# A change to a kernel

A Trainium2 kernel in raw Bass. Each change is traced through the code before it is run; then its result is given, and at the end why.

## The inputs

From the reference program:

~~~python
D_MODEL = 1024
BATCH = 1
SEQ = 512
DEPTH = 2
GRID_W = 64
CTX_LEN = 256
N_MIXERS = 3
RW_HEAD = 64
RW_HEADS = D_MODEL // RW_HEAD
RW_DECAY_LORA = 64
RW_AAA_LORA = 64
RW_GATE_LORA = 128
AT_HEAD = 128
AT_Q_HEADS = D_MODEL // AT_HEAD
AT_KV_HEADS = 2
Q_BLOCK = 128
ROPE_BASE = 10000.0
NA_HEAD = 64
NA_HEADS = D_MODEL // NA_HEAD
WIN_H = 8
WIN_W = 16
D_FF = -(-8 * D_MODEL // (3 * 256)) * 256
N_RWKV = len(range(0, DEPTH, N_MIXERS))
N_GQA = len(range(1, DEPTH, N_MIXERS))
N_NA = len(range(2, DEPTH, N_MIXERS))
RMS_EPS = 1e-6
LNX_EPS = 64e-5
NORM_EPS = 1e-12
kernel_name = "hybrid_rwkv7_gqa_natten_prefix_dit"
~~~

The reference program's inputs, by name, type and shape:

~~~text
x: float32 [1, 512, 1024]
c: float32 [1, 1024]
ctx: float32 [1, 256, 1024]
c_ctx: float32 [1024]
mod_w: float32 [2, 1024, 6144]
mod_b: float32 [2, 6144]
norm_mix: float32 [2, 1024]
norm_ffn: float32 [2, 1024]
ff_w1: float32 [2, 1024, 2816]
ff_w3: float32 [2, 1024, 2816]
ff_w2: float32 [2, 2816, 1024]
rw_mu: float32 [1, 6, 1024]
rw_wr: float32 [1, 1024, 1024]
rw_wk: float32 [1, 1024, 1024]
rw_wv: float32 [1, 1024, 1024]
rw_wo: float32 [1, 1024, 1024]
rw_w0: float32 [1, 2, 1024]
rw_w1: float32 [1, 2, 1024, 64]
rw_w2: float32 [1, 2, 64, 1024]
rw_a0: float32 [1, 2, 1024]
rw_a1: float32 [1, 2, 1024, 64]
rw_a2: float32 [1, 2, 64, 1024]
rw_g1: float32 [1, 1024, 128]
rw_g2: float32 [1, 128, 1024]
rw_kk: float32 [1, 1024]
rw_ka: float32 [1, 1024]
rw_rk: float32 [1, 16, 64]
rw_lnx_g: float32 [1, 1024]
rw_lnx_b: float32 [1, 1024]
at_wq: float32 [1, 1024, 1024]
at_wk: float32 [1, 1024, 256]
at_wv: float32 [1, 1024, 256]
at_wo: float32 [1, 1024, 1024]
at_gq: float32 [1, 128]
at_gk: float32 [1, 128]
na_wqkv: float32 [0, 1024, 3072]
na_wo: float32 [0, 1024, 1024]
na_gq: float32 [0, 64]
na_gk: float32 [0, 64]
na_rpb: float32 [0, 16, 15, 31]
~~~

## The kernel

This version passes the check below. Parts that the changes do not touch are left out, as marked.

~~~python
from contextlib import ExitStack
import numpy as np
import concourse.bass as bass
from concourse import mybir
F32 = mybir.dt.float32
F32R = mybir.dt.float32r
ALU = mybir.AluOpType
ACT = mybir.ActivationFunctionType
AX = mybir.AxisListType.X
P = 128
D = 1024
CT = D // P
CTX, LAT = 256, 512
TOK = CTX + LAT
SEGS = ((0, CTX), (CTX, LAT))
# ... lines 16 to 34 left out
    def __init__(self, eng, sem):
        self.eng, self.sem, self.off, self.n, self.outer = eng, sem, 0, 0, []
# ... lines 37 to 47 left out
def signal(eng, ins, sem, value):
    ins.then_inc(sem, 1)
    eng.wait_ge(sem, value)
# ... lines 51 to 61 left out
class Core:
    def __init__(self, nc, ctx):
        self.nc, self.ctx, self.count = nc, ctx, 0
    def sb(self, name, shape):
        return self.ctx.enter_context(self.nc.sbuf_tensor(name, shape, F32))
    def sem(self, name):
        return self.ctx.enter_context(self.nc.semaphore(name))
# ... lines 69 to 71 left out
class Modulation:
    def __init__(self, c, ctx, d, name, deep):
        sb = lambda n, s: ctx.enter_context(c.nc.sbuf_tensor(f"{name}_{n}", s, F32))
        sem = lambda n: ctx.enter_context(c.nc.semaphore(f"{name}_{n}"))
        self.c, self.nc, self.deep = c, c.nc, deep
        self.raw = [sb(f"raw{s}", [P, 4, MOD_W]) for s in range(deep)]
        self.row = sb("row", [P, MOD_W])
        self.loaded = [sem(f"loaded{s}") for s in range(deep)]
        self.product, self.copied, self.turned, self.stored = (sem(n) for n in ("product", "row_copied", "turned", "stored"))
        self.src = d["mod_w"].rearrange("l (k p) e -> l p k e", p=P)
        self.first = 0
# ... lines 83 to 87 left out
        l, at = n // (MOD_BLOCKS // 2), n % (MOD_BLOCKS // 2) * MOD_W
# ... lines 89 to 109 left out
    def copy(self, act, n):
        m = n - self.first
        act.wait_ge(self.product, 2 * m + 2)
        need(act, self.turned, m)
        self.nc.scalar.copy(self.row[:], self.bank(m)[:, 0:MOD_W]).then_inc(self.copied, 1)
    def store(self, dve, n):
        m, c = n - self.first, self.c
        dve.wait_ge(self.turned, m + 1)
        mod = c.mod[:].rearrange("p l m r -> p (l m) r")
# ... lines 119 to 121 left out
    def gain(self, dve, l, kind, base, r):
# ... lines 123 to 125 left out
def opening(c, d, a, spilled):
    nc = c.nc
    T = TOK // P
    with ExitStack() as ctx:
        sb = lambda n, s: ctx.enter_context(nc.sbuf_tensor(n, s, F32))
        sem = lambda n: ctx.enter_context(nc.semaphore(n))
        rows = [sb(f"par_rows{n}", [P, P]) for n in range(3)]
        xt, xs, h = sb("xt", [P, T, D]), sb("x_scaled", [P, T, D]), sb("x_channels", [P, CT, TOK])
        squares, std = sb("x_squares", [P, T]), sb("x_std", [P, T])
# ... lines 135 to 139 left out
        squared, rooted, inverted, scaled = (sem(n) for n in ("x_squared", "x_rooted", "x_inverted", "x_was_scaled"))
# ... lines 141 to 161 left out
        with nc.Block() as block:
# ... lines 163 to 233 left out
            def _(dve):
# ... lines 235 to 267 left out
                for r in range(2):
                    mods.gain(v, 0, 0, PNM, r).then_inc(gains, 1)
                dve.wait_ge(gains, 2)
                for k in range(CT):
                    dve.wait_ge(s_turned, k + 1)
                    v.tensor_scalar(a[:, k, CTX + 2:TOK + 2], scaled_bank(k)[1][:, 0:LAT], c.gain[:, 0, 0, 0, k:k + 1],
                                    c.mod[:, 0, k, 0:1], ALU.mult, ALU.add).then_inc(a_lat, 1)
# ... lines 275 to 277 left out
            def _(act):
# ... lines 279 to 282 left out
                for t in range(T):
                    if t in (0, 2):
                        act.wait_ge(x_loaded[t // 2], 16)
                    nc.scalar.activation(xs[:, t, :], xt[:, t, :], ACT.Square, accum_out=squares[:, t:t + 1]).then_inc(squared, 1)
                act.wait_ge(squared, T)
                nc.scalar.activation(std[:], squares[:], ACT.Sqrt, scale=1.0 / D, bias=c.eps[:, 0:1]).then_inc(rooted, 1)
# ... lines 289 to 291 left out
                for k in range(CT):
                    act.wait_ge(s_turned, k + 1)
                    nc.scalar.activation(a[:, k, 1:CTX + 1], scaled_bank(k)[0][:, 0:CTX], ACT.Identity,
                                         scale=c.gain[:, 0, 0, 1, k:k + 1], bias=c.mod[:, 0, k, 1:2]).then_inc(a_ctx, 1)
# ... lines 296 to 361 stand in the diff
        self.nc = c.nc
        self.raw, self.hi, self.lo = sb("raw", F32), sb("hi", F32R), sb("lo", F32R)
        self.loaded, (self.rounded, self.rest, self.product) = c.weight_sems[0:2], c.weight_sems[2:5]
        self.at, self.loads = c.weight_units, c.weight_loads
        c.weight_units, c.weight_loads = c.weight_units + units, [c.weight_loads[s] + loads[s] for s in range(2)]
# ... lines 367 to 376 left out
    def subtract(self, eng, n, s, k_tiles):
        eng.wait_ge(self.rounded, self.at + n + 1)
# ... lines 379 to 381 left out
def three_passes(pe, out, w, x, first, last):
    pe.matmul(out, w[0], x[0], start=first, stop=False)
    pe.matmul(out, w[0], x[1], start=False, stop=False)
    return pe.matmul(out, w[1], x[0], start=False, stop=last)
def rwkv_inputs(c, d, a, xx, hidden, full, dram):
    nc = c.nc
    with ExitStack() as ctx:
        sb = lambda n, s, dt=F32: ctx.enter_context(nc.sbuf_tensor(n, s, dt))
        sem = lambda n: ctx.enter_context(nc.semaphore(n))
        w = SplitWeights(c, ctx, "proj", CT, 3 * (CT + 1), (15, 14))
        mods = Modulation(c, ctx, d, "mod1", 3)
        mods.first = MOD_EARLY
# ... lines 394 to 406 left out
        AHEAD = 6
        def mods_after(u):
            counts = [4 if n % (CT + 1) == CT else 1 for n in range(UNITS - 1)] + [0]
            first = MOD_EARLY + AHEAD + sum(counts[:u])
            return list(range(first, min(first + counts[u], MOD_BLOCKS)))
        class Unit:
            def __init__(self, first, i=0):
                if isinstance(i, int):
                    first, i = first + 2 * i, 0
                self.i, self.n, self.s = i, first + 2 * i, first % 2
                self.loads = first // 2 + i + (1 if first >= (CT, 2 * CT + 1)[self.s] else 0)
                self.first = first
# ... lines 419 to 460 left out
        with nc.Block() as block:
# ... lines 462 to 501 left out
            def _(pe):
                class Pe(Part):
                    eng = pe
                    def product(self, u, q, tile):
# ... lines 506 to 513 left out
                        first = static and tile in (0, CT)
# ... lines 515 to 523 left out
                    def mod(self, n):
# ... lines 525 to 530 left out
            def _(dve):
                v = nc.vector
                class Dve(Part):
                    eng = dve
                    def shift(self, k):
                        v.tensor_tensor(xx[:, k, :], a[:, k, 0:PAD], a[:, k, 2:PAD + 2], ALU.add).then_inc(shifted, 1)
                        dve.wait_ge(shifted, 2 * k + 1)
                        v.scalar_tensor_tensor(xx[:, k, :], xx[:, k, :], 0.5, a[:, k, 1:PAD + 1], ALU.mult, ALU.subtract)\
                            .then_inc(shifted, 1)
                        dve.wait_ge(shifted, 2 * k + 2)
                    def mod(self, n):
# ... lines 542 to 593 left out
            def _(pool):
                class Pool(Part):
                    eng = pool
                    def mix(self, q, k, s):
                        m = CT * q + k
                        pool.wait_ge(mix_rounded, m + 1)
                        signal(pool, nc.gpsimd.tensor_tensor(column(mix_lo[q % 2], k), full[s][:],
                                                             column(mix_hi[q % 2], k).bitcast(F32), ALU.subtract), mix_rest, m + 1)
                schedule(Pool())
# ... lines 603 to 606 left out
    def __init__(self, g):
        self.g, self.t, self.j = g, g // PER_PAIR, g % PER_PAIR
        self.third, self.parity, self.pair = g % 3, g % 2, self.t % 2
        self.lowest = (GROUP * self.j, (0, 8, 4)[self.j])
# ... lines 611 to 615 left out
    def __init__(self):
        self.total, self.number, self.key = {}, {}, {}
# ... lines 618 to 623 left out
def recurrence(c, d, dram, hidden, full):
    nc = c.nc
    with ExitStack() as ctx:
        sb = lambda n, s: ctx.enter_context(nc.sbuf_tensor(n, s, F32))
        sem = lambda n: ctx.enter_context(nc.semaphore(n))
# ... lines 629 to 642 left out
        ident, centre = sb("ident_heads", [P, CH]), sb("centre_heads", [P, CH])
# ... lines 644 to 656 left out
        tables, masks_loaded, stored = sem("head_tables"), sem("masks_loaded"), sem("pair_stored")
# ... lines 658 to 671 left out
        before = lambda e: ep[0][:, :, 0:CH] if e == 0 else ep[1][:, :, 1:]
        through = lambda e: ep[0][:, :, 1:] if e == 0 else ep[1][:, :, 0:CH]
# ... lines 674 to 971 left out
        with nc.Block() as block:
# ... lines 973 to 1201 left out
                    def spread(self, bank, norm):
                        for i in range(TOK // P):
                            for h in range(2):
                                mm = pe.matmul(tokens_of(bank)[half(h), i * P:(i + 1) * P],
                                               norm[:, 2 * i + h:2 * i + h + 1].to_broadcast([P, CH]), c.ident[:],
                                               start=True, stop=True)
                        return mm
# ... lines 1209 to 1246 left out
            def _(dve):
                v = nc.vector
                class Dve(Part):
# ... lines 1250 to 1285 left out
                    def feature(self, t, name):
# ... lines 1287 to 1339 left out
                        elif name == "gated":
                            after(dve, use, t, "gate", "y_bonus")
                            need(dve, stored, 16 * t)
                            ins = v.tensor_tensor(gated[:], y_sb[:], tokens_of(work(use, "side", t, "gate")), ALU.mult)
# ... lines 1344 to 1356 left out
            def _(act):
                a = nc.scalar
                class Act(Part):
# ... lines 1360 to 1386 left out
                    def feature(self, t, name):
# ... lines 1388 to 1397 left out
                        elif name in ("sigmoid0", "sigmoid1", "sigmoid2", "sigmoid3"):
# ... lines 1399 to 1405 left out
                            ins = a.activation(dst[:], tokens_of(work(use, "side", t, name.replace("sigmoid", "map"))), ACT.Sigmoid,
                                               bias=col((PW0, PW0 + CT, PA0, PA0 + CT)[m], t))
# ... lines 1408 to 1428 left out
                        elif name == "y_root":
                            after(act, use, t, "y_sum")
                            ins = a.activation(norm_y[:], work(use, "side", t, "y_sum")[:, 0:2 * (TOK // P)], ACT.Sqrt,
                                               scale=1.0 / CH, bias=c.eps[:, 1:2])
# ... lines 1433 to 1436 left out
            def _(pool):
                g = nc.gpsimd
                class Pool(Part):
                    def diag(self, G):
# ... lines 1441 to 1444 left out
                        for e in range(2):
                            at = G.lowest[e]
                            ins = g.tensor_tensor(diag[G.parity][:, e], ident[:].unsqueeze(1).to_broadcast([P, GROUP, CH]),
# ... lines 1448 to 1463 left out
                    def feature(self, t, name):
# ... lines 1465 to 1467 left out
                        if name in ("b_gate0", "b_gate1"):
                            e = int(name[6])
                            after(pool, use, t, f"key_gate{e}", "kk_scale")
                            ins = g.tensor_tensor(b_in[s][e][:], b_in[s][e][:], kk[:], ALU.mult)
                        elif name in ("k_gate0", "k_gate1"):
                            e = int(name[6])
                            after(pool, use, t, f"key_gate{e}")
                            ins = g.tensor_tensor(k_in[s][e][:], k_in[s][e][:], k_s[s][:], ALU.mult)
                        elif name == "k_sum":
                            after(pool, use, t, "k_gate0", "k_gate1", "kk_sum")
                            ins = g.tensor_tensor(tmp[:], k_in[s][0][:], k_in[s][1][:], ALU.add)
                        elif name in ("r_decay0", "r_decay1"):
# ... lines 1480 to 1484 left out
                            ins = g.tensor_tensor(ar[s][e][:, :, 1, :], chunks(r_s[s]), through(e), ALU.mult)
# ... lines 1486 to 1488 left out
                                g.tensor_copy(ends[s][:, 0, :], ep[0][:, :, CH:CH + 1].rearrange("p n o -> p (n o)"))
                                ins = g.tensor_copy(ends[s][:, 1, :], ep[1][:, :, 0:1].rearrange("p n o -> p (n o)"))
                        ins.then_inc(features["pool"], 1)
# ... lines 1492 to 1498 stand in the diff
    with ExitStack() as ctx:
        w = SplitWeights(c, ctx, name, CT, CT, (CT // 2, CT // 2))
        added = ctx.enter_context(nc.semaphore(f"{name}_added"))
        if from_dram:
            x_hi, x_lo, h_loaded = (ctx.enter_context(nc.semaphore(f"{name}_{n}")) for n in (
                "rhs_rounded", "rhs_rest", "residual_loaded"))
            x_loaded = [ctx.enter_context(nc.semaphore(f"{name}_rhs_loaded{n}")) for n in range(2)]
            whole = ctx.enter_context(nc.sbuf_tensor(f"{name}_rhs", [P, CT, TOK], F32))
        view = weight.rearrange("(k p) e -> p k e", p=P)
        with nc.Block() as block:
            @block.sync
            def _(sp):
                def pair(i):
                    for s in range(2):
                        cols = slice(s * P, s * P + P) if isinstance(i, int) else bass.ds((2 * i + s) * P, P)
                        w.load(sp, 2 * i + s, s, view[:, :, cols])
                        if from_dram and isinstance(i, int):
                            part = slice(4 * s, 4 * s + 4)
                            sp.dma_start(whole[:, part, :], from_dram[0][:, part, :]).then_inc(x_loaded[s], 16)
                    if from_dram and isinstance(i, int):
                        sp.dma_start(h[:], from_dram[1]).then_inc(h_loaded, 16)
                by_two(sp, 0, CT // 2, pair)
            @block.tensor
            def _(pe):
                def pair(i):
                    for s in range(2):
                        n = 2 * i + s
                        pe.wait_ge(w.rest, w.at + n + 1)
# ... lines 1527 to 1534 left out
                        mm.then_inc(w.product, 1)
                by_two(pe, 0, CT // 2, pair)
            @block.scalar
            def _(act):
                def pair(i):
                    for s in range(2):
                        w.round(act, 2 * i + s, s, i, CT)
                        if from_dram and isinstance(i, int):
# ... lines 1543 to 1549 stand in the diff
                    dve.wait_ge(w.product, w.at + m + 1)
                    for q, (at, width) in enumerate(segs):
                        r = 1 if at == 0 else 0
                        gate = c.mod[:, layer, :, r][:, bass.ds(gate_row + m, 1)]
# ... lines 1554 to 1567 left out
                    pair(0)
                    dve.wait_ge(h_loaded, 16)
                    by_two(dve, 1, CT // 2, pair)
                else:
# ... lines 1572 to 1578 stand in the diff
    HT = FT // 2
    UP, UNITS = 2 * HT, 2 * HT + CT
    at0 = segs[0][0]
    with ExitStack() as ctx:
# ... lines 1583 to 1589 stand in the diff
            "activated", "multiplied", "g_rounded", "g_rest", "added"))
        up = [d[n][layer].rearrange("(k p) e -> p k e", p=P) for n in ("ff_w1", "ff_w3")]
        down = d["ff_w2"][layer].rearrange("(k p) e -> p k e", p=P)
        def halves(eng, tile, outputs):
# ... lines 1594 to 1601 left out
        with nc.Block() as block:
            @block.sync
            def _(sp):
                def tile(half, m, parity):
                    col = (half * HT + m) * P
                    cols = slice(col, col + P) if isinstance(m, int) else bass.ds(col, P)
                    for s in range(2):
                        w.load(sp, UNITS * half + 2 * m + s, s, up[s][:, :, cols])
                def outputs(half, j):
                    for s in range(2):
                        col = (2 * j + s) * P
                        cols = slice(col, col + P) if isinstance(j, int) else bass.ds(col, P)
                        w.load(sp, UNITS * half + UP + 2 * j + s, s, down[:, half * HT:(half + 1) * HT, cols])
# ... lines 1615 to 1626 stand in the diff
                                                  (hi[:, k, at:at + width], lo[:, k, at:at + width]),
                                                  k == 0, k == CT - 1)
                        mm.then_inc(w.product, 1)
                def outputs(half, j):
                    for s in range(2):
                        pe.wait_ge(w.rest, w.at + UNITS * half + UP + 2 * j + s + 1)
                        if not isinstance(j, int):
                            pe.wait_ge(added, ns * (CT * half + 2 * j + s - 1))
                        for k in range(HT):
# ... lines 1636 to 1639 left out
                            for q, (at, width) in enumerate(segs):
                                g = slice(at - at0, at - at0 + width)
                                mm = three_passes(pe, c.bank[4 + 2 * s + q][:, 0:width],
                                                  (w.hi[s][:, k, :], w.lo[s][:, k, :]),
# ... lines 1644 to 1649 stand in the diff
                def finish(half, m, parity, s):
                    t = HT * half + m
                    if s == 0:
                        act.wait_ge(w.product, w.at + UNITS * half + 2 * m + 1)
# ... lines 1654 to 1657 left out
                    else:
                        act.wait_ge(multiplied, t + 1)
                        at = bass.ds(m, 1) if not isinstance(m, int) else slice(m, m + 1)
                        signal(act, nc.scalar.copy(g_hi[:, at, :].rearrange("p o t -> p (o t)"), prod[:]),
                               g_rounded, t + 1)
                def tile(half, m, parity):
                    for s in range(2):
# ... lines 1665 to 1679 stand in the diff
                    t = HT * half + m
                    dve.wait_ge(w.product, w.at + UNITS * half + 2 * m + 2)
                    dve.wait_ge(activated, t + 1)
                    for q, (at, width) in enumerate(segs):
                        g = slice(at - at0, at - at0 + width)
                        ins = nc.vector.tensor_tensor(prod[:, g], c.bank[4 * parity + 2 + q][:, 0:width], silu[:, g], ALU.mult)
# ... lines 1686 to 1691 left out
                def add(half, m, s):
                    dve.wait_ge(w.product, w.at + UNITS * half + UP + m + 1)
                    for q, (at, width) in enumerate(segs):
                        r = 1 if at == 0 else 0
                        gate = c.mod[:, layer, :, r][:, bass.ds(40 + m, 1)]
                        signal(dve, nc.vector.scalar_tensor_tensor(
                            h[:, m, at:at + width], c.bank[4 + 2 * s + q][:, 0:width], gate, h[:, m, at:at + width],
                            ALU.mult, ALU.add), added, ns * (CT * half + m) + q + 1)
                def tile(half, m, parity):
                    for s in range(2):
                        w.subtract(dve, UNITS * half + 2 * m + s, s, CT)
# ... lines 1703 to 1710 stand in the diff
                    for s in range(2):
                        w.subtract(dve, UNITS * half + UP + 2 * j + s, s, HT)
                        if not isinstance(j, int):
# ... lines 1714 to 1723 stand in the diff
    with ExitStack() as ctx:
# ... lines 1725 to 1738 stand in the diff
        wk = d["at_wk"][0].rearrange("(k p) e -> p k e", p=P)
        wq = d["at_wq"][0].rearrange("(k p) e -> p k e", p=P)
        def segs_of(n):
            return SEGS if isinstance(n, int) and n < KV_HEADS else SEGS[1:]
        def steps(eng, step, order=None):
# ... lines 1744 to 1753 left out
        with nc.Block() as block:
            @block.sync
            def _(sp):
                sp.dma_start(wv[:], d["at_wv"][0].rearrange("(k p) e -> p k e", p=P)).then_inc(v_loaded, 16)
                for s in range(2):
                    w.load(sp, s, s, wk[:, :, s * P:(s + 1) * P])
                for t, s in ((cos, "k_cos"), (sin, "k_sin"), (swap, "k_swap")):
                    sp.dma_start(t[:], d[s]).then_inc(tables, 16)
                with sp.Fori(0, HEADS // 2) as i:
                    for s in range(2):
                        w.load(sp, 2 * i + s + KV_HEADS, s, wq[:, :, bass.ds((2 * i + s) * P, P)])
# ... lines 1765 to 1782 stand in the diff
                        pe.wait_ge(w.rest, w.at + n + 1)
                        need(pe, copied, n - 1)
                        for kt in range(CT):
# ... lines 1786 to 1789 left out
                        mm.then_inc(w.product, 1)
                    if there(n - 1):
                        pe.wait_ge(squared, n)
# ... lines 1793 to 1796 left out
                        mm.then_inc(summed, 1)
                    if there(n - 2):
                        if isinstance(n, int) and n == KV_HEADS:
                            pe.wait_ge(tables, 48)
                        pe.wait_ge(normed, n - 1)
                        need(pe, rotated, n - 2)
                        for b in range(2):
                            mm = pe.matmul(c.bank[4][half(b), 0:LAT], swap[half(b), half(b)], raw[s][half(b), CTX:TOK],
                                           start=True, stop=True)
                        mm.then_inc(swapped, 1)
# ... lines 1807 to 1820 stand in the diff
                    if there(n - 1):
                        act.wait_ge(summed, n)
                        need(act, normed, n - 1)
                        for at, width in segs_of(n - 1):
                            ins = nc.scalar.activation(std[:, at:at + width], c.bank[5 + (at > 0)][:, 0:width], ACT.Sqrt,
                                                       scale=1.0 / P, bias=c.eps[:, 0:1])
                        ins.then_inc(rooted, 1)
                    if there(n):
                        act.wait_ge(w.product, w.at + n + 1)
                        need(act, rotated, n - 1)
                        need(act, summed, n - 1)
                        for at, width in segs_of(n):
                            ins = nc.scalar.copy(raw[s][:, at:at + width], c.bank[2 * s + (at > 0)][:, 0:width])
                        signal(act, ins, copied, n + 1)
                        at = segs_of(n)[0][0]
                        nc.scalar.activation(sq[s][:, at:], raw[s][:, at:], ACT.Square).then_inc(squared, 1)
# ... lines 1837 to 1844 stand in the diff
                        w.subtract(pool, n + 1, 1 - s, CT)
                steps(pool, step)
            @block.vector
            def _(dve):
                order = Order(dve, order_sem)
                v_ = nc.vector
                def step(n, s, i=None):
# ... lines 1852 to 1865 left out
                    if there(n - 1):
                        at = segs_of(n - 1)[0][0]
                        gain = PGK if at == 0 else PGQ
                        dve.wait_ge(rooted, n)
                        order(v_.reciprocal(std[:, at:], std[:, at:]))
# ... lines 1871 to 1877 stand in the diff
    QT = LAT // P
    T = TOK // P
    HALF = TOK // 2
# ... lines 1881 to 1883 left out
    with ExitStack() as ctx:
        sb = lambda n, s: ctx.enter_context(nc.sbuf_tensor(n, s, F32))
        sem = lambda n: ctx.enter_context(nc.semaphore(n))
# ... lines 1887 to 1889 left out
        scored, maxed, expd, scaled, turned, copied, out_ready, out_rounded, out_rest, order = (
# ... lines 1891 to 1896 left out
        with nc.Block() as block:
# ... lines 1898 to 1938 left out
            def _(act):
# ... lines 1940 to 1944 left out
                def copy(n):
                    h, at = n // QT, n % QT * P
                    act.wait_ge(turned, n + 1)
                    need(act, out_ready, h - 1)
                    signal(act, nc.scalar.copy(pt[h % 2][:, :, at:at + P].rearrange("p (b s) t -> p b s t", b=2),
                                               c.banks[:, 4:6, 0:HALF].rearrange("p b (s t) -> p b s t", t=P)), copied, n + 1)
# ... lines 1951 to 1964 left out
            def _(dve):
                step = Order(dve, order)
                v_ = nc.vector
# ... lines 1968 to 1972 left out
                def scale(n):
                    s = n % 3
                    dve.wait_ge(expd, n + 1)
                    step(v_.reciprocal(rec[:, s:s + 1], den[:, s:s + 1]))
                    signal(dve, v_.tensor_scalar(prob[s][:], prob[s][:], rec[:, s:s + 1], None, ALU.mult), scaled, n + 1)
                def rest(h):
# ... lines 1979 to 1990 left out
def store(c, h, out):
    nc = c.nc
    T = LAT // P
    with ExitStack() as ctx:
        y = ctx.enter_context(nc.sbuf_tensor("y_rows", [P, T, D], F32))
        turned, copied, stored = (ctx.enter_context(nc.semaphore(n)) for n in ("out_turned", "out_turned_copied", "stored"))
        rows = out[0].rearrange("(t p) e -> t p e", p=P)
        with nc.Block() as block:
            @block.tensor
            def _(pe):
                for t in range(T):
                    for q in range(2):
                        n = 2 * t + q
                        if n >= 4:
                            pe.wait_ge(copied, n - 3)
                        for k in range(4):
                            mm = pe.transpose(c.bank[n % 4][:, k * P:(k + 1) * P],
                                              h[:, 4 * q + k, CTX + t * P:CTX + (t + 1) * P], c.ident[:])
                        mm.then_inc(turned, 1)
            @block.vector
            def _(dve):
                for n in range(2 * T):
                    dve.wait_ge(turned, n + 1)
                    nc.vector.tensor_copy(y[:, n // 2, 512 * (n % 2):512 * (n % 2) + 512], c.bank[n % 4][:])\
                        .then_inc(copied, 1)
            @block.sync
            def _(sp):
                for t in range(T):
                    sp.wait_ge(copied, 2 * t + 2)
                    sp.dma_start(rows[t], y[:, t, :]).then_inc(stored, 16)
                sp.wait_ge(stored, 16 * T)
def backbone(nc, d, out):
    with ExitStack() as ctx:
        c = Core(nc, ctx)
        c.banks = ctx.enter_context(nc.psum_tensor("banks", [P, 8, 512], F32))
        c.bank = [c.banks[:, n, :] for n in range(8)]
        c.pair = [c.banks[:, n:n + 2, :].rearrange("p b s -> p (b s)") for n in (4, 6)]
        c.ident, c.ones_head, c.ones = c.sb("ident", [P, P]), c.sb("ones_head", [P, P]), c.sb("ones", [P, P])
        c.fold = c.sb("fold", [P, 2])
        c.par, c.mod, c.gain = c.sb("par", [P, NPAR]), c.sb("mod", [P, 2, 48, 2]), c.sb("gain", [P, 2, 2, 2, CT])
        c.cond, c.eps = c.sb("cond", [P, CT, 32]), c.sb("eps", [P, 2])
        rkv_dram = [nc.dram_tensor(n, [P, CT, TOK], F32, kind="Internal").ap() for n in ("r_all", "k_all", "v_all", "mixed_all")]
# ... lines 2033 to 2041 stand in the diff
        with nc.sbuf_tensor("hidden", [P, 3, TOK], F32) as hidden, nc.sbuf_tensor("mix_full0", [P, PAD], F32) as full0, \
                nc.sbuf_tensor("mix_full1", [P, PAD], F32) as full1:
            full = (full0, full1)
            with nc.sbuf_tensor("shifted", [P, CT, PAD], F32) as xx, nc.sbuf_tensor("normed", [P, CT, PAD + 2], F32) as a:
                opening(c, d, a, spill)
# ... lines 2047 to 2061 stand in the diff
        "rw_ka", "rw_rk", "rw_lnx_g", "rw_lnx_b", "at_wq", "at_wk", "at_wv", "at_wo", "at_gq", "at_gk"]
def shape_tables():
    f = np.float32
    i, j = np.indices((P, P))
# ... lines 2066 to 2103 left out
~~~

## The check

Each version is built for the chip and then run in the instruction-level simulator with its race detector on. The run must end, and the outputs must be finite and agree with the reference within bounds. A version can fail by a data race, a semaphore race, a deadlock, NaN or inf, wrong values, a read of memory that it has not written, or a refusal by the build. The simulator fills memory that was never written with NaN and refuses most reads of bytes that still belong to an earlier tile.

## Change 1, to the kernel above

~~~diff
--- before.py
+++ after.py
@@ -296,66 +296,83 @@
                 for n in (8, 9):
                     mods.copy(act, n)
 class Norm:
-    def __init__(self, c, ctx, name, h, layer, kind, hi, lo, segs):
-        sb = lambda n, s: ctx.enter_context(c.nc.sbuf_tensor(f"{name}_{n}", s, F32))
-        self.c, self.h, self.layer, self.kind, self.hi, self.lo, self.segs = c, h, layer, kind, hi, lo, segs
-        self.std, self.scaled = sb("std", [P, TOK]), sb("scaled", [P, 2, TOK])
-        self.full = sb("full", [P, 2, TOK])
-        (self.squared, self.summed, self.rooted, self.inverted, self.normed, self.written, self.rounded,
+    LATENT, CONTEXT = 4, 5
+    def __init__(self, c, h, layer, kind, hi, lo, segs):
+        self.c, self.nc, self.h, self.layer, self.kind, self.hi, self.lo, self.segs = c, c.nc, h, layer, kind, hi, lo, segs
+        self.at0 = segs[0][0]
+        self.blocks = range(self.at0 // P, TOK // P)
+        self.x, self.pool_sum, self.rows = c.norm_x, c.norm_acc, c.norm_rows
+        (self.squared, self.pooled, self.summed, self.rooted, self.inverted, self.spread_done, self.normed, self.rounded,
          self.rest) = c.norm_sems
-        self.tiles, self.before = CT * c.norms, c.norm_segs
-        c.norms, c.norm_segs = c.norms + 1, c.norm_segs + len(segs)
-        self.number = c.norms
-        self.at0 = segs[0][0]
-        self.banks = {CTX: c.bank[6], 0: c.bank[7]}
+        self.number, self.steps = c.norms, c.norm_steps
+        self.tiles = CT * self.number
+        c.norms, c.norm_steps = c.norms + 1, c.norm_steps + CT * len(segs)
+    def clear(self, pool):
+        self.nc.gpsimd.memset(self.pool_sum[:], 0.0).then_inc(self.pooled, 1)
+    def square(self, act, m, s):
+        act.wait_ge(self.pooled, 7 * self.number + 1 + m)
+        act.activation(self.x[:, s:s + 1, self.at0:], self.h[:, bass.ds(m, 1), self.at0:], ACT.Square).then_inc(self.squared, 1)
+    def accumulate(self, pool, m, s):
+        pool.wait_ge(self.squared, self.tiles + 1 + m)
+        pool.wait_ge(self.pooled, 7 * self.number + 1 + m)
+        pool.tensor_tensor(self.pool_sum[:, self.at0:], self.pool_sum[:, self.at0:], self.x[:, s, self.at0:], ALU.add)\
+            .then_inc(self.pooled, 1)
+    def table(self, act):
+        act.activation(self.rows[:, CT - 1:CT], self.c.eps[:, 0:1], ACT.Sqrt)
+    def last_squares(self, act):
+        for b in range(2):
+            act.activation(self.x[:, b, self.at0:], self.h[:, CT - 2 + b, self.at0:], ACT.Square).then_inc(self.squared, 1)
+    def sums(self, pe):
+        c = self.c
+        pe.wait_ge(self.pooled, 7 * (self.number + 1))
+        for n, i in enumerate(self.blocks):
+            pe.matmul(c.bank[n][:, 0:1], self.pool_sum[:, i * P:(i + 1) * P], c.ones[:, 0:1], start=True, stop=False)
+        for b in range(2):
+            pe.wait_ge(self.squared, self.tiles + CT - 1 + b)
+            for n, i in enumerate(self.blocks):
+                mm = pe.matmul(c.bank[n][:, 0:1], self.x[:, b, i * P:(i + 1) * P], c.ones[:, 0:1], start=False, stop=(b == 1))
+        mm.then_inc(self.summed, 1)
+    def root(self, act):
+        n = len(self.blocks)
+        act.wait_ge(self.summed, self.number + 1)
+        act.activation(self.rows[:, 0:n], self.c.banks[:, 0:n, 0], ACT.Sqrt, scale=1.0 / D, bias=self.c.eps[:, 0:1])\
+            .then_inc(self.rooted, 1)
+    def invert(self, dve):
+        n = len(self.blocks)
+        dve.wait_ge(self.rooted, self.number + 1)
+        dve.reciprocal(self.rows[:, 0:n], self.rows[:, 0:n]).then_inc(self.inverted, 1)
+    def spread(self, pe):
+        pe.wait_ge(self.inverted, self.number + 1)
+        for n, i in enumerate(self.blocks):
+            out = self.spread_of(0 if i < CTX // P else CTX)
+            at = i * P if i < CTX // P else i * P - CTX
+            mm = pe.matmul(out[:, at:at + P], self.rows[:, n:n + 1].to_broadcast([P, P]), self.c.ident[:], start=True, stop=True)
+        mm.then_inc(self.spread_done, 1)
+    def spread_of(self, at):
+        return self.c.bank[self.CONTEXT if at == 0 else self.LATENT]
+    def scale(self, dve, k):
+        dve.wait_ge(self.spread_done, self.number + 1)
+        if k >= 3:
+            dve.wait_ge(self.rest, self.steps + len(self.segs) * (k - 2))
+        for at, n in self.segs:
+            r = 1 if at == 0 else 0
+            dve.scalar_tensor_tensor(self.x[:, k % 3, at:at + n], self.h[:, k, at:at + n],
+                                     self.c.gain[:, self.layer, self.kind, r, k:k + 1], self.spread_of(at)[:, 0:n],
+                                     ALU.mult, ALU.mult).then_inc(self.normed, 1)
+    def shift(self, k, at):
+        return self.c.mod[:, self.layer, 24 * self.kind + k, (1 if at == 0 else 0):(2 if at == 0 else 1)]
+    def high(self, act, k):
+        for q, (at, n) in enumerate(self.segs):
+            act.wait_ge(self.normed, self.steps + len(self.segs) * k + q + 1)
+            act.activation(self.hi[:, k, at:at + n], self.x[:, k % 3, at:at + n], ACT.Identity, bias=self.shift(k, at))\
+                .then_inc(self.rounded, 1)
+    def low(self, dve, k):
+        for q, (at, n) in enumerate(self.segs):
+            dve.wait_ge(self.rounded, self.steps + len(self.segs) * k + q + 1)
+            dve.scalar_tensor_tensor(self.lo[:, k, at:at + n], self.x[:, k % 3, at:at + n], self.shift(k, at),
+                                     self.hi[:, k, at:at + n].bitcast(F32), ALU.add, ALU.subtract).then_inc(self.rest, 1)
     def ready(self, pe, k):
-        pe.wait_ge(self.rest, self.tiles + k + 1)
-    def sums(self, pe):
-        for k in range(CT):
-            pe.wait_ge(self.squared, self.tiles + k + 1)
-            for at, n in self.segs:
-                mm = pe.matmul(self.banks[at][:, 0:n], self.c.ones[:], self.full[:, k % 2, at:at + n],
-                               start=(k == 0), stop=(k == CT - 1))
-            mm.then_inc(self.summed, 1)
-    def squares(self, act):
-        for k in range(CT):
-            if k >= 2:
-                act.wait_ge(self.summed, self.tiles + k - 1)
-            signal(act, act.activation(self.full[:, k % 2, self.at0:], self.h[:, k, self.at0:], ACT.Square),
-                   self.squared, self.tiles + k + 1)
-    def write(self, act):
-        c, ns, at0 = self.c, len(self.segs), self.at0
-        act.wait_ge(self.summed, self.tiles + CT)
-        for at, n in self.segs:
-            act.activation(self.std[:, at:at + n], self.banks[at][:, 0:n], ACT.Sqrt, scale=1.0 / D,
-                           bias=c.eps[:, 0:1]).then_inc(self.rooted, 1)
-        for k in range(CT):
-            act.wait_ge(self.normed, self.tiles + k + 1)
-            if k >= 2:
-                act.wait_ge(self.rest, self.tiles + k - 1)
-            for at, n in self.segs:
-                r = 1 if at == 0 else 0
-                act.activation(self.full[:, k % 2, at:at + n], self.scaled[:, k % 2, at:at + n], ACT.Identity,
-                               scale=c.gain[:, self.layer, self.kind, r, k:k + 1],
-                               bias=c.mod[:, self.layer, 24 * self.kind + k, r:r + 1]).then_inc(self.written, 1)
-            act.wait_ge(self.written, CT * self.before + ns * (k + 1))
-            act.copy(self.hi[:, k, at0:TOK], self.full[:, k % 2, at0:]).then_inc(self.rounded, 1)
-    def scale(self, dve):
-        ns, at0 = len(self.segs), self.at0
-        def scale(k):
-            if k >= 2:
-                dve.wait_ge(self.written, CT * self.before + ns * (k - 1))
-            dve.tensor_tensor(self.scaled[:, k % 2, at0:], self.h[:, k, at0:], self.std[:, at0:], ALU.mult)\
-                .then_inc(self.normed, 1)
-        dve.wait_ge(self.rooted, self.before + ns)
-        signal(dve, dve.reciprocal(self.std[:, at0:], self.std[:, at0:]), self.inverted, self.number)
-        scale(0)
-        for k in range(CT):
-            if k + 1 < CT:
-                scale(k + 1)
-            dve.wait_ge(self.rounded, self.tiles + k + 1)
-            dve.tensor_tensor(self.lo[:, k, at0:TOK], self.full[:, k % 2, at0:], self.hi[:, k, at0:TOK].bitcast(F32),
-                              ALU.subtract).then_inc(self.rest, 1)
+        pe.wait_ge(self.rest, self.steps + len(self.segs) * (k + 1))
 class SplitWeights:
     def __init__(self, c, ctx, name, k_tiles, units, loads):
         sb = lambda n, dt: [ctx.enter_context(c.nc.sbuf_tensor(f"{name}_{n}{s}", [P, k_tiles, P], dt)) for s in range(2)]
@@ -1492,7 +1509,7 @@
                 pool.wait_ge(tables, 6)
                 pool.wait_ge(masks_loaded, 64)
                 schedule(Pool())
-def dense(c, name, weight, hi, lo, segs, h, layer, gate_row, from_dram=None):
+def dense(c, name, weight, hi, lo, segs, h, layer, gate_row, norm, from_dram=None):
     nc = c.nc
     ns = len(segs)
     at0 = segs[0][0]
@@ -1543,7 +1560,17 @@
                             act.wait_ge(x_loaded[s], 16)
                             for k in range(4 * s, 4 * s + 4):
                                 signal(act, nc.scalar.copy(hi[:, k, at0:TOK], whole[:, k, at0:TOK]), x_hi, k + 1)
+                        if not isinstance(i, int):
+                            act.wait_ge(added, ns * (2 * i + s - 1))
+                            norm.square(act, 2 * i + s - 2, s)
                 by_two(act, 0, CT // 2, pair)
+                norm.table(act)
+            @block.gpsimd
+            def _(pool):
+                norm.clear(pool)
+                with pool.Fori(1, CT // 2) as i:
+                    for s in range(2):
+                        norm.accumulate(pool, 2 * i + s - 2, s)
             @block.vector
             def _(dve):
                 def add(m, s):
@@ -1572,7 +1599,7 @@
                     by_two(dve, 0, CT // 2, pair)
                 add(CT - 2, 0)
                 add(CT - 1, 1)
-def feed_forward(c, d, h, hi, lo, layer, segs):
+def feed_forward(c, d, h, hi, lo, layer, segs, norm, following=None):
     nc = c.nc
     name = f"ffn{layer}"
     ns = len(segs)
@@ -1583,7 +1610,6 @@
         sb = lambda n, s: ctx.enter_context(nc.sbuf_tensor(f"{name}_{n}", s, F32))
         sem = lambda n: ctx.enter_context(nc.semaphore(f"{name}_{n}"))
         w = SplitWeights(c, ctx, name, HT, 2 * UNITS, (UNITS, UNITS))
-        norm = Norm(c, ctx, f"norm_{name}", h, layer, 1, hi, lo, segs)
         g_hi, g_lo = (ctx.enter_context(nc.sbuf_tensor(f"{name}_{n}", [P, HT, TOK - at0], F32R)) for n in ("g_hi", "g_lo"))
         silu, prod = sb("silu", [P, TOK - at0]), sb("gated", [P, TOK - at0])
         activated, multiplied, g_rounded, g_rest, added = (sem(n) for n in (
@@ -1615,12 +1641,23 @@
                 halves(sp, tile, outputs)
             @block.tensor
             def _(pe):
+                def first_tile():
+                    for k in range(CT):
+                        norm.ready(pe, k)
+                        for s in range(2):
+                            if k == 0:
+                                pe.wait_ge(w.rest, w.at + s + 1)
+                            for q, (at, width) in enumerate(segs):
+                                mm = three_passes(pe, c.bank[2 * s + q][:, 0:width], (w.hi[s][:, k, :], w.lo[s][:, k, :]),
+                                                  (hi[:, k, at:at + width], lo[:, k, at:at + width]), k == 0, k == CT - 1)
+                            if k == CT - 1:
+                                mm.then_inc(w.product, 1)
                 def tile(half, m, parity):
+                    if isinstance(m, int) and half == 0:
+                        return first_tile()
                     for s in range(2):
                         pe.wait_ge(w.rest, w.at + UNITS * half + 2 * m + s + 1)
                         for k in range(CT):
-                            if isinstance(m, int) and half == s == 0:
-                                norm.ready(pe, k)
                             for q, (at, width) in enumerate(segs):
                                 mm = three_passes(pe, c.bank[4 * parity + 2 * s + q][:, 0:width],
                                                   (w.hi[s][:, k, :], w.lo[s][:, k, :]),
@@ -1644,6 +1681,7 @@
                                                   (g_hi[:, k, g], g_lo[:, k, g]), k == 0, k == HT - 1)
                         mm.then_inc(w.product, 1)
                 norm.sums(pe)
+                norm.spread(pe)
                 halves(pe, tile, outputs)
             @block.scalar
             def _(act):
@@ -1665,15 +1703,32 @@
                         w.round(act, UNITS * half + 2 * m + s, s, UNITS // 2 * half + m, CT)
                         if not isinstance(m, int):
                             finish(half, m - 1, 1 - parity, s)
-                        elif half == 0 and s == 1:
-                            norm.write(act)
+                        elif half == 0 and s == 0:
+                            norm.high(act, 0)
+                        elif half == 0:
+                            for k in range(1, CT):
+                                norm.high(act, k)
                 def outputs(half, j):
                     for s in range(2):
                         w.round(act, UNITS * half + UP + 2 * j + s, s, UNITS // 2 * half + HT + j, HT)
                         if isinstance(j, int):
                             finish(half, HT - 1, 0, s)
-                norm.squares(act)
+                        elif half and following:
+                            act.wait_ge(added, ns * (CT + 2 * j + s - 1))
+                            following.square(act, 2 * j + s - 2, s)
+                norm.last_squares(act)
+                norm.root(act)
                 halves(act, tile, outputs)
+                if following:
+                    following.table(act)
+            @block.gpsimd
+            def _(pool):
+                if following:
+                    pool.wait_ge(norm.summed, norm.number + 1)
+                    following.clear(pool)
+                    with pool.Fori(1, CT // 2) as j:
+                        for s in range(2):
+                            following.accumulate(pool, 2 * j + s - 2, s)
             @block.vector
             def _(dve):
                 def multiply(half, m, parity):
@@ -1703,8 +1758,13 @@
                         if isinstance(m, int):
                             if half:
                                 add(0, CT - 2 + s, s)
-                            elif s == 1:
-                                norm.scale(dve)
+                            elif s == 0:
+                                norm.scale(dve, 1)
+                            else:
+                                for k in range(CT):
+                                    if k + 2 < CT:
+                                        norm.scale(dve, k + 2)
+                                    norm.low(dve, k)
                         elif s == 1:
                             multiply(half, m - 1, 1 - parity)
                 def outputs(half, j):
@@ -1714,10 +1774,12 @@
                             add(half, 2 * j - 2 + s, s)
                         elif s == 1:
                             multiply(half, HT - 1, 0)
+                norm.invert(dve)
+                norm.scale(dve, 0)
                 halves(dve, tile, outputs)
                 for s in range(2):
                     add(1, CT - 2 + s, s)
-def qkv(c, d, h, hi, lo, q, k, v):
+def qkv(c, d, h, hi, lo, q, k, v, norm):
     nc = c.nc
     NH = KV_HEADS + HEADS
     KVD = KV_HEADS * P
@@ -1725,14 +1787,16 @@
         sb = lambda n, s: ctx.enter_context(nc.sbuf_tensor(n, s, F32))
         sem = lambda n: ctx.enter_context(nc.semaphore(n))
         w = SplitWeights(c, ctx, "qk_w", CT, NH, (NH // 2, NH // 2))
-        norm = Norm(c, ctx, "norm1", h, 1, 0, hi, lo, SEGS)
+        V_BANKS = (0, 1, 2, 3, 6, 7)
         wv = sb("wv", [P, CT, KVD])
         wv_hi, wv_lo = (ctx.enter_context(nc.sbuf_tensor(n, [P, CT, KVD], F32R)) for n in ("wv_hi", "wv_lo"))
         cos, sin, swap = sb("cos", [P, LAT]), sb("sin", [P, LAT]), sb("swap", [P, P])
         raw = [sb(f"qk_raw{s}", [P, TOK]) for s in range(2)]
         sq = [sb(f"qk_sq{s}", [P, TOK]) for s in range(2)]
         std, turned = sb("qk_std", [P, TOK]), sb("qk_turned", [P, LAT])
-        tables, v_loaded, v_rounded, v_rest = sem("rope_loaded"), sem("wv_loaded"), sem("wv_rounded"), sem("wv_rest")
+        first, second = slice(0, CT // 2), slice(CT // 2, CT)
+        tables, v_loaded, v_rounded = sem("rope_loaded"), sem("wv_loaded"), sem("wv_rounded")
+        v_rest = [sem(f"wv_rest{n}") for n in range(2)]
         v_product, v_copied = sem("v_product"), sem("v_copied")
         copied, squared, summed, rooted, normed, swapped, rotated, order_sem = (sem(n) for n in (
             "qk_copied", "qk_squared", "qk_summed", "qk_rooted", "qk_normed", "qk_swapped", "qk_rotated", "qk_dve_order"))
@@ -1765,18 +1829,17 @@
             @block.tensor
             def _(pe):
                 norm.sums(pe)
-                pe.wait_ge(v_rest, 1)
-                for t in range(TOK // P):
-                    if t >= 2:
-                        pe.wait_ge(v_copied, t - 1)
-                    at = slice(t * P, (t + 1) * P)
-                    for kt in range(CT):
-                        if t == 0:
-                            norm.ready(pe, kt)
-                        mm = three_passes(pe, c.bank[6 + t % 2][:, 0:KVD],
-                                          (hi[:, kt, at], lo[:, kt, at]),
+                norm.spread(pe)
+                for kt in range(CT):
+                    norm.ready(pe, kt)
+                    if kt % (CT // 2) == 0:
+                        pe.wait_ge(v_rest[kt // (CT // 2)], 1)
+                    for t in range(TOK // P):
+                        at = slice(t * P, t * P + P)
+                        mm = three_passes(pe, c.bank[V_BANKS[t]][:, 0:KVD], (hi[:, kt, at], lo[:, kt, at]),
                                           (wv_hi[:, kt, :], wv_lo[:, kt, :]), kt == 0, kt == CT - 1)
-                    mm.then_inc(v_product, 1)
+                        if kt == CT - 1:
+                            mm.then_inc(v_product, 1)
                 pe.wait_ge(v_copied, TOK // P)
                 def step(n, s, i=None):
                     if there(n):
@@ -1807,14 +1870,17 @@
                 steps(pe, step)
             @block.scalar
             def _(act):
-                norm.squares(act)
+                norm.last_squares(act)
+                norm.root(act)
                 act.wait_ge(v_loaded, 16)
-                nc.scalar.copy(wv_hi[:], wv[:]).then_inc(v_rounded, 1)
+                for part in (first, second):
+                    nc.scalar.copy(wv_hi[:, part, :], wv[:, part, :]).then_inc(v_rounded, 1)
+                for k_tile in range(CT):
+                    norm.high(act, k_tile)
                 w.round(act, 0, 0, 0, CT)
-                norm.write(act)
                 for t in range(TOK // P):
                     act.wait_ge(v_product, t + 1)
-                    signal(act, nc.scalar.copy(v[:, t, :], c.bank[6 + t % 2][:, 0:KVD]), v_copied, t + 1)
+                    signal(act, nc.scalar.copy(v[:, t, :], c.bank[V_BANKS[t]][:, 0:KVD]), v_copied, t + 1)
                 def step(n, s, i=None):
                     if not isinstance(n, int) or n + 1 < NH:
                         w.round(act, n + 1, 1 - s, pair_of(n, s, i), CT)
@@ -1837,8 +1903,9 @@
                 steps(act, step)
             @block.gpsimd
             def _(pool):
-                pool.wait_ge(v_rounded, 1)
-                signal(pool, nc.gpsimd.tensor_tensor(wv_lo[:], wv[:], wv_hi[:].bitcast(F32), ALU.subtract), v_rest, 1)
+                pool.wait_ge(v_rounded, 2)
+                nc.gpsimd.tensor_tensor(wv_lo[:, second, :], wv[:, second, :], wv_hi[:, second, :].bitcast(F32), ALU.subtract)\
+                    .then_inc(v_rest[1], 1)
                 w.subtract(pool, 0, 0, CT)
                 def step(n, s, i=None):
                     if not isinstance(n, int) or n + 1 < NH:
@@ -1871,7 +1938,16 @@
                         x = raw[1 - s]
                         signal(dve, v_.scalar_tensor_tensor(x[:, at:], x[:, at:], c.par[:, gain:gain + 1], std[:, at:],
                                                             ALU.mult, ALU.mult), normed, n)
-                norm.scale(dve)
+                norm.invert(dve)
+                norm.scale(dve, 0)
+                dve.wait_ge(v_rounded, 1)
+                v_.tensor_tensor(wv_lo[:, first, :], wv[:, first, :], wv_hi[:, first, :].bitcast(F32), ALU.subtract)\
+                    .then_inc(v_rest[0], 1)
+                norm.scale(dve, 1)
+                for k_tile in range(CT):
+                    if k_tile + 2 < CT:
+                        norm.scale(dve, k_tile + 2)
+                    norm.low(dve, k_tile)
                 steps(dve, step, order)
 def attend(c, q, k, v, o_hi, o_lo):
     nc = c.nc
@@ -2033,9 +2109,9 @@
         spill = nc.dram_tensor("residual", [P, CT, TOK], F32, kind="Internal").ap()
         both, latent = SEGS, SEGS[1:]
         c.spilled, c.first_loaded = c.sem("tokens_spilled"), c.sem("first_pair_loaded")
-        c.norms, c.norm_segs = 0, 0
+        c.norms, c.norm_steps = 0, 0
         c.norm_sems = [c.sem(f"norm_{n}") for n in (
-            "squared", "summed", "rooted", "inverted", "normed", "written", "rounded", "rest")]
+            "squared", "pooled", "summed", "rooted", "inverted", "spread", "normed", "rounded", "rest")]
         c.weight_sems = [c.sem(f"weights_{n}") for n in ("loaded0", "loaded1", "rounded", "rest", "product")]
         c.weight_units, c.weight_loads = 0, [0, 0]
         wide = lambda n, dt=F32: nc.sbuf_tensor(n, [P, CT, TOK], dt)
@@ -2047,15 +2123,17 @@
                 rwkv_inputs(c, d, a, xx, hidden, full, rkv_dram)
             recurrence(c, d, rkv_dram, hidden, full)
         h = c.sb("residual_stream", [P, CT, TOK])
+        c.norm_x, c.norm_acc, c.norm_rows = c.sb("norm_x", [P, 3, TOK]), c.sb("norm_squares", [P, TOK]), c.sb("norm_rows", [P, CT])
         with wide("operand_hi", F32R) as hi, wide("operand_lo", F32R) as lo:
-            dense(c, "rwkv_out", d["rw_wo"][0], hi, lo, both, h, 0, 16, from_dram=(rkv_dram[3], spill))
-            feed_forward(c, d, h, hi, lo, 0, both)
+            norms = [Norm(c, h, layer, kind, hi, lo, segs) for layer, kind, segs in ((0, 1, both), (1, 0, both), (1, 1, latent))]
+            dense(c, "rwkv_out", d["rw_wo"][0], hi, lo, both, h, 0, 16, norms[0], from_dram=(rkv_dram[3], spill))
+            feed_forward(c, d, h, hi, lo, 0, both, norms[0], norms[1])
             with nc.sbuf_tensor("q_heads", [P, HEADS, LAT], F32) as q, nc.sbuf_tensor("k_heads", [P, KV_HEADS, TOK], F32) as k, \
                     nc.sbuf_tensor("v_rows", [P, TOK // P, KV_HEADS * P], F32) as v:
-                qkv(c, d, h, hi, lo, q, k, v)
+                qkv(c, d, h, hi, lo, q, k, v, norms[1])
                 attend(c, q, k, v, hi[:, :, CTX:TOK], lo[:, :, CTX:TOK])
-            dense(c, "att_out", d["at_wo"][0], hi, lo, latent, h, 1, 16)
-            feed_forward(c, d, h, hi, lo, 1, latent)
+            dense(c, "att_out", d["at_wo"][0], hi, lo, latent, h, 1, 16, norms[2])
+            feed_forward(c, d, h, hi, lo, 1, latent, norms[2])
         store(c, h, out)
 _INS = ["x", "c", "ctx", "c_ctx", "mod_w", "mod_b", "norm_mix", "norm_ffn", "ff_w1", "ff_w3", "ff_w2", "rw_mu", "rw_wr",
         "rw_wk", "rw_wv", "rw_wo", "rw_w0", "rw_w1", "rw_w2", "rw_a0", "rw_a1", "rw_a2", "rw_g1", "rw_g2", "rw_kk",
~~~

### Trace

1. Hunks in diff order.
 - `Norm`: private `std`, `scaled`, `full` go. Shared `norm_x` [P,3,TOK], `norm_acc` [P,TOK] and `norm_rows` [P,CT] come. The nine semaphores are reordered, sums move to banks 0 to 5 column 0, and the spread goes to banks 4 and 5.
 - `dense`: takes `norm`; ScalarE squares inside the loop, and a new GpSimd body accumulates.
 - `feed_forward`: takes `norm` and `following`; adds `first_tile`, a new order of `high`, `scale` and `low`, and a GpSimd body.
 - `qkv`: `V_BANKS`, a k-outer V product, `v_rest` split in two, `wv_lo` split between VectorE and GpSimd.
 - `backbone`: new semaphore names, buffers and three `Norm` objects.

2. Semaphore unpacking. The list has nine names, "squared", "pooled", "summed", "rooted", "inverted", "spread", "normed", "rounded", "rest". The tuple has nine targets in that same order. `number` is now 0, 1, 2; `tiles` is 0, 8, 16; `steps` is 0, 16, 32. `summed`, `rooted`, `inverted` and `spread_done` each rise once per norm, and their waits use `number + 1`. These agree.

3. Does `pooled` count to 7 per norm? `clear` adds one, and `pool.Fori(1, CT // 2)` gives i = 1, 2, 3, so m = 2i+s-2 runs 0 to 5: six more. For norm 0, `square(0)` waits `pooled` ≥ 1, accumulate 0 waits `squared` ≥ 1 and brings `pooled` to 2, and `square(1)` waits 2. The last, m = 5, waits 6 and leaves 7, the value PE wants in `pe.wait_ge(self.pooled, 7 * (self.number + 1))`. Norm 1 starts at 8, norm 2 at 15. Slot s of `x` is reused at m only after accumulate m-1, later than the needed m-2.

4. Are the squared rows of `h` final? In `dense`, `act.wait_ge(added, ns * (2 * i + s - 1))` at i=1, s=0, ns=2 asks for 2, which is both segments of row 0; at i=3, s=1 it asks for 12, the end of row 5. In `feed_forward`, `ns * (CT + 2 * j + s - 1)` at j=1, s=0 is 18; `add(1, 0, 0)` signals 17 and 18. Correct. Could it form a cycle? ScalarE has issued round 2j+s before waiting, VectorE subtracts that unit and then adds row 2j+s-2, whose product needs only earlier units. No cycle.

5. Reuse between norms. `following.clear` waits `norm.summed`, which PE raises on its last sum matmul, after all reads of `pool_sum`. `following.square(0)` overwrites slot 0, last read by `low(6)`. It stands behind `added` values from half 1. Those need products made after `norm.ready(7)`, hence after `low(7)`. `low` itself waited for the `high` that read the same slot. Ordered.

6. `last_squares` writes slots 0 and 1 with no wait on `pooled`, while accumulates 4 and 5 read those slots. Is that a race? The accumulates sit in the GpSimd body of the preceding `nc.Block`, and `last_squares` opens the next one. The close rests on the join at the end of a Block, as does the freeing of each block's SBUF tensors. No printed line shows its drain, so a small doubt stays.

7. Sums in PSUM. `start=True` goes to banks 0 to 5, one group per bank, then two accumulating passes with `start=False`. The Trainium skill's PSUM page says `first_mm` clears bits over its whole bank, which harms nothing where each bank holds a single group. The operand shapes are lhsT [128,128] and rhs [128,1], giving [128,1]. `root` reads `banks[:, 0:n, 0]` into `rows[:, 0:n]`, both [128,6], or [128,4] for the latent norm.

8. Spread. `rows[:, n:n+1].to_broadcast([P, P])` times `ident` puts rows[j] at column j on every partition. Blocks 0 and 1 go to bank 5 columns 0 to 255, blocks 2 to 5 to bank 4 columns 0 to 511. Several `start=True` share a bank, but each is a complete one-matmul group in its own columns. The overwrite of banks 4 and 5 follows `inverted`, hence the root's read. For latent, i=2 is rows column 0 and at=0: consistent.

9. `scale`, `high`, `low`. For k=3 in norm 0, `scale` waits `rest` ≥ 2, both segments of `low(0)`; slot 0 is then free. For k=7 it waits 10, `low(4)`. VectorE runs invert, scale 0, subtract 0, scale 1, subtract 1, then scale 2, low 0, scale 3, low 1 and so on. ScalarE runs round 0, high 0, round 1, high 1 to 7. `high(1)` needs scale 1, which needs only round 0; scale 2 follows round 1, already issued. `low(0)` waits `rounded` 2, from `high(0)`. No hang. `scale` has one PSUM tensor input, legal on VectorE; `low` computes x + shift - hi, the residual of `high`'s Identity with bias.

10. `first_tile` in banks 0 to 3: the root has read them, since `spread` waited `inverted`. The next tile has parity 1 and writes banks 4 to 7, where `scale` reads 4 and 5. PE has passed `ready(7)`, `low(7)` waits `rounded`, and that waits `scale(7)`. Closed. `w.product` rises twice, s=0 then s=1, both at k=7, as `finish` and `multiply` expect.

11. qkv. V groups take six separate banks 0,1,2,3,6,7, away from 4 and 5 still read by `scale`. All six stay open from kt=0 to 7, which separate banks permit. `v_product` rises in t order at kt=7, and ScalarE copies the same `V_BANKS[t]`; heads begin after `v_copied` reaches 6. `wv_lo[first]` is written by VectorE after `v_rounded` 1, the second half by GpSimd after 2, and PE waits each at kt=0 and kt=4. ScalarE puts V rounding before `high(0)`, and VectorE has run `scale(0)` by then, so nothing waits in a circle.

12. First writers and engines. `norm_acc` is memset before use, `norm_x` slots are written by squares or `scale`, and `rows` columns 0 to n-1 by `root`; `table` touches only column 7. GpSimd touches only SBUF, so the ban on PSUM holds. Space: 15,360 bytes leave the norm-bearing blocks and 12,320 arrive; `dense` and `attend` grow, though `dense` lacks the large ffn tensors.

13. Weighing: no count, bank or formula disagrees. The riskiest access is `last_squares` over slots 0 and 1 after the pool loop, closed by the Block boundary. The next is tile 1 over banks 4 and 5, closed by `pe.wait_ge(self.rest, ...)` at k=7. The forecast is that the version passes.

Verdict before the run: it passes the check (chance of passing: 77 in 100).

### Result

The version passed the check. It also gave the right result on a Trainium2 chip.

## Why change 1 passed

A near version failed with a data race:

~~~text
RaceCondition: Single-core race (core 0)
READ(norm_squares) without proper synchronization with prior op WRITE(norm_squares) which is Pool instruction #325, but this READ is only synchronized with Pool instructions through #324.
Prior Instruction I-20881 :  PL Memset out=[dt.float32@norm_squares_set:[[768, 128], [1, 768]]] mode=Const constant=0  update:S[norm_pooled]++1
Current Instruction I-19253 :  PE Matmult wait:S[norm_pooled]>=7 out=[dt.float32@banks_set:[[4096, 128], [1, 1]]] in=[dt.float32@ones_set:[[128, 128], [1, 1]], dt.float32@norm_squares_set:[[768, 128], [1, 128]]] start_tensor_calc=True stop_tensor_calc=False tile_size=(128, 128) tile_position=(0, 0) 
~~~

From that version to this one:

~~~diff
--- before.py
+++ after.py
@@ -1725,4 +1725,5 @@
             def _(pool):
                 if following:
+                    pool.wait_ge(norm.summed, norm.number + 1)
                     following.clear(pool)
                     with pool.Fori(1, CT // 2) as j:
~~~

The fragile place is the hand-over of `norm_squares` from one norm to the next. In the first `feed_forward`, PE's `sums` for norm 0 read `pool_sum` while the GpSimd body of the same Block would, without a wait, open with `following.clear(pool)`, a memset of the same buffer for norm 1. PE's `pe.wait_ge(self.pooled, 7 * (self.number + 1))` only shows that norm 0's clear and six accumulates are done. It holds back nothing that comes later.

`pool.wait_ge(norm.summed, norm.number + 1)` closes this. `summed` rises on the final sum matmul, which follows all six reads of `pool_sum`, and the Trainium skill's TensorE page says matmuls complete in program order.

The near version lacks just that line. Its message names a Pool Memset on `norm_squares` that updates `norm_pooled`, and a PE Matmult with `norm_pooled` >= 7 covered only through Pool #324, while the Memset is #325. The threshold 7 is norm 0's, met when Pool #324 is done, so the Memset that follows is norm 1's clear, the eighth increment. The deciding rule, shown by the message, is that a read needs an ordering with every write to its bytes. On a chip the memset could zero sums still being read (not run).

The trace in hindsight. The forecast was right. Step 5 decided it: it names the wait on `norm.summed` before `following.clear` and gives the reason, that PE raises it after all reads of `pool_sum`. Step 1 is false on one point: it says that nine semaphores are reordered, but the old list has eight; `written` goes, `pooled` and `spread` come, and the other seven keep their order. Nothing later rests on it. Recounts agree: 7 `pooled` increments per norm, waits of 18 and 12 on `added`, 10 on `rest` at k=7, and 15,360 against 12,320 bytes. Step 13 ranked `last_squares` first; the near run shows that the clear races without its wait. Step 6 rested on an unprinted join at the Block's end; the simulator pass settles that doubt for the simulator. Step 10's parity rests on the left-out lines of `halves`, and step 4's `dense` adds on an `add` body that is left out in part.

To carry over. When a change shares one accumulator between successive stages and clears it for the next on another engine in the same Block as the last reader, check that the clear waits for that reader's completion signal or one that follows it. A consumer's wait on a producer count does not hold back the next clear.
